# A change to a kernel

A Trainium2 kernel in raw Bass. Each change is traced through the code before it is run; then its result is given, and at the end why.

## The inputs

From the reference program:

~~~python
D_MODEL = 1024
BATCH = 1
SEQ = 256
DEPTH = 2
GRID_W = 64
CTX_LEN = 256
BLOCK = 128
ROPE_BASE = 10000.0
EPS = 1e-6
NEG_INF = -1e30
DA_HEADS = 4
DA_DIM = 32
DA_VDIM = 2 * DA_DIM
HY_WIDTH = 256
HY_SHORT = 3
HY_BANDS = 16
HY_EMB = 1 + 2 * HY_BANDS
HY_FF = 64
HY_SHIFT = 0.05
HY_FAST_DECAY = 0.3
HY_SLOW_DECAY = 1.5
HY_TARGET = 1e-2
WA_HEADS = 4
WA_KV_HEADS = 2
WA_GROUP = WA_HEADS // WA_KV_HEADS
WA_DIM = 64
WINDOW = 128
CF_WIDTH = 256
CF_TAPS = 31
N_BRANCH = 4
BRANCH_W = 256
N_GROUPS = 4
EXP_PER_GROUP = 4
N_EXPERTS = N_GROUPS * EXP_PER_GROUP
TOP_K = 2
D_EXPERT = 512
MOE_BLOCK = 256
OFF_A = 0
W_A = 4 * DA_HEADS * DA_DIM + DA_HEADS * DA_VDIM
OFF_B = OFF_A + W_A
W_B = 3 * HY_WIDTH
OFF_C = OFF_B + W_B
W_C = (WA_HEADS + 2 * WA_KV_HEADS) * WA_DIM
OFF_D = OFF_C + W_C
W_D = 2 * CF_WIDTH
OFF_G = OFF_D + W_D
D_IN = OFF_G + N_BRANCH * D_MODEL
kernel_name = 'hybrid_diffusion_trunk'
~~~

The reference program's inputs, by name, type and shape:

~~~text
x: float32 [1, 256, 1024]
c: float32 [1, 1024]
ctx: float32 [1, 256, 1024]
c_ctx: float32 [1024]
w_mod: float32 [2, 1024, 6144]
b_mod: float32 [2, 6144]
norm1_g: float32 [2, 1024]
norm2_g: float32 [2, 1024]
w_in: float32 [2, 1024, 6656]
b_gate: float32 [2, 4096]
da_qn: float32 [2, 32]
da_kn: float32 [2, 32]
da_lam: float32 [2, 4, 32]
da_subln: float32 [2, 64]
hy_conv_w: float32 [2, 3, 768]
hy_conv_b: float32 [2, 768]
hf_w1: float32 [2, 33, 64]
hf_b1: float32 [2, 64]
hf_w2: float32 [2, 64, 64]
hf_b2: float32 [2, 64]
hf_w3: float32 [2, 64, 64]
hf_b3: float32 [2, 64]
hf_w4: float32 [2, 64, 512]
hf_freq: float32 [2, 64]
hy_bias: float32 [2, 256]
wa_qn: float32 [2, 64]
wa_kn: float32 [2, 64]
wa_sink: float32 [2, 4]
cf_dw_w: float32 [2, 31, 256]
cf_dw_b: float32 [2, 256]
cf_ln_g: float32 [2, 256]
cf_ln_b: float32 [2, 256]
w_branch: float32 [2, 4, 256, 1024]
w_out: float32 [2, 1024, 1024]
w_rg: float32 [2, 1024, 4]
b_rg: float32 [2, 4]
w_re: float32 [2, 1024, 16]
b_re: float32 [2, 16]
w1: float32 [2, 16, 1024, 512]
w3: float32 [2, 16, 1024, 512]
w2: float32 [2, 16, 512, 1024]
~~~

## The kernel

This version passes the check below. Parts that the changes do not touch are left out, as marked.

~~~python
import math
from contextlib import ExitStack
import concourse.bass as bass
from concourse import mybir
import numpy as np
ALU = mybir.AluOpType
ACT = mybir.ActivationFunctionType
AX = mybir.AxisListType
F32 = mybir.dt.float32
I32 = mybir.dt.int32
U32 = mybir.dt.uint32
BF16 = mybir.dt.bfloat16
P = 128
D = 1024
KD = D // P
DEPTH = 2
SEQ = 256
# ... lines 18 to 24 left out
FE = 512
# ... lines 26 to 31 left out
WCH = 4096
SCRATCH = 8192
W_ZD, W_ZB, W_ZAQ, W_ZAK, W_ZC, W_GATE, N_WIN = 0, 2, 5, 6, 8, 10, 26
# ... lines 35 to 39 left out
NC = 195
R_QN, R_KN, R_WQ, R_WK, R_BR, R_SINK, R_LAM = 0, 32, 64, 128, 192, 212, 216
NR = 344
# ... lines 43 to 49 left out
def constants():
# ... lines 51 to 76 left out
    win = np.exp(-tl.astype(f) * deltas[None].astype(f)) + 0.05
    win2 = np.concatenate([win, win], 1)
# ... lines 79 to 81 left out
    def rope(d):
        qd = d // 4
        inv = 10000.0 ** (-np.arange(qd, dtype=f) / qd)
        row, col = np.arange(SEQ) // 64, np.arange(SEQ) % 64
        c, s = [], []
        for pos in (row, col):
# ... lines 88 to 96 left out
    cc, sc = rope(64)
    rank = np.tile(np.arange(4, 0, -1.0), (P, 1))
    before = (i[:, None] < i[None]) / 256.0
# ... lines 100 to 105 left out
    parts = dict(ident=np.eye(P), feat=featT, win=tiles(win2), mean=np.full((P, P), 1 / 256), dft=tiles(dft),
                 idft=tiles(idft), mask=mask.reshape(P, -1),
                 cosa=ca, sina=sa, cosc=cc, sinc=sc, rank=rank, before=before, expert=expert, token=token, slot=slot, heads=heads, quarter=quarter)
# ... lines 109 to 115 left out
FILTER_AT, REST_AT = CONST_AT["win"][0], CONST_AT["idft"][0]
# ... lines 117 to 144 left out
def mod_steps(l, chunks):
    out = []
    for c in chunks:
        out += [("T", ("mod", l, c)), ("S", ("modrow", l, c))]
        out += [("T", ("modT", l, c)), ("V", ("modcol", l, c))]
    return out
def turned_mod(l, ch):
    return ch >= 4 if l == 0 else ch not in (4, 5)
def modv_steps(l, ch):
    return [("V", ("modv", l, ch, b, v)) for b in range(4) for v in range(mod_streams(l, ch))]
def mod_streams(l, ch):
    return 1 if l == DEPTH - 1 and ch >= 4 else 2
def mod_ready(l, ch):
    return modv_steps(l, ch)[-1][1] if turned_mod(l, ch) else ("modcol", l, ch)
def spreader(ch):
    return "V" if ch < 6 else "S"
# ... lines 161 to 163 left out
def filter_groups(l):
    net = [[("T", ("hf", l, n)), ("V", ("hfarg", l, n)), ("S", ("hfsin", l, n))] for n in (1, 2, 3)]
    net += [[("T", ("hf4", l, i)), ("V", ("hfwin", l, i)), ("S", ("hfsq", l, i))] for i in range(2)]
    spectrum = [[("T", ("fnorm", l)), ("V", ("fnorms", l))]]
    spectrum += [[("T", ("fdft", l, m)), ("S", ("fdftout", l, m))] for m in range(4)]
    return net, spectrum
def kept_busy(l, where, n):
    return [("T", ("busy", l, where, n))] if n else []
def norm_steps(l, n, tiles):
    out = [("S", ("sq", l, n, t)) for t in tiles]
    out += [("V", ("rstd", l, n, tiles[0], tiles[-1] + 1))]
    out += [("V", ("scale", l, n, t)) for t in tiles]
    return out
def modulated_half(l, n, half):
    out = [("V", ("modfin", l, n, half))]
    for k in range(4 * half, 4 * half + 4):
        out += [("T", ("hT", l, n, k)), ("V" if k % 2 else "S", ("hTout", l, n, k))]
    return out
def modulated_steps(l, n):
    return modulated_half(l, n, 0) + modulated_half(l, n, 1)
def turned_pairs(l, s):
    return [[("T", ("hTpair", l, k, s)), ("V" if k % 2 else "S", ("hTpairout", l, k, s))] for k in range(KD // 2)]
def boundary_steps(l):
# ... lines 187 to 191 left out
    o += [("V", ("scale", l + 1, 1, t)) for t in range(2)]
    for pair, mix in zip(turned_pairs(l + 1, 0), mixes[5:] + [[]]):
        o += mix[1:] + pair
    return o + [("V", ("xup2", l, t)) for t in (2, 3)] + [("S", ("sq", l + 1, 1, t)) for t in (2, 3)]
def context_steps(l):
    o = [("V", ("rstd", l, 1, 2, 4))] + [("V", ("scale", l, 1, t)) for t in (2, 3)]
    return o + [g for pair in turned_pairs(l, 1) for g in pair]
def layer_order(l):
    tt = live(l)
    pads = [("V", ("pads", l)), ("S", ("lamexp", l)), ("V", ("lam", l))]
    if l == 0:
# ... lines 203 to 213 stand in the diff
    zb = [[("T", ("zB", l, j)), ("S", ("zBout", l, j))] for j in range(6)]
    zc_ = [[("T", ("zC", l, t)), ("S", ("zCout", l, t))] for t in range(TILES)]
    hyconv = [[("V", ("hyconv", l, j))] for j in range(6)]
# ... lines 217 to 224 stand in the diff
    for i in range(2):
        o += [("T", ("vxT", l, i)), ("S", ("vxTout", l, i))]
    o += cfconv[1, 1] + zc_[2] + dft[0] + dft[1] + dft[2] + dft[3]
    o += [("T", ("lnmean", l)), ("V", ("xc", l)), ("S", ("xcsq", l)), ("V", ("spec", l))] + zc_[3]
    o += [("T", ("lnvar", l))]
    for j in range(2):
        o += [("T", ("idft", l, j)), ("V", ("hyout", l, j))]
    o += [("V", ("lnv", l)), ("S", ("lntanh", l)), ("V", ("lnout", l))]
    def gate_groups(bi, first):
        out = []
        for j in range(KD):
            out += [[("T", ("gate", l, bi, j)), ("S", ("gtanh", l, bi, j))],
                    [("T", ("br", l, bi, j)), ("V", ("gmul", l, bi, j))]
                    + ([] if first else [("P", ("gadd", l, bi, j))])]
# ... lines 239 to 262 left out
    def attention(b, products, passes, behind):
# ... lines 264 to 267 left out
        for n, two in enumerate(pairs):
            out += [("T", ("s" + b, l, t, h, q)) for t, h in two for q in range(2 if b == "A" else 1)]
            normed = ended if b == "A" else []
# ... lines 271 to 278 left out
            out += [s for t in normed for s in (("T", ("yM", l, t)), ("V", ("yrA", l, t)))]
# ... lines 280 to 283 left out
            out += [s for t in normed for s in (("T", ("yR", l, t)), ("V", ("ynA", l, t)))]
# ... lines 285 to 301 left out
    net, spectrum = filter_groups(l + 1) if l + 1 < DEPTH else ([], [])
    last_gates = last_gates[1:]
    n = len(last_gates) if l == 0 else len(last_gates) // 2
    o += merge(spread(last_gates[:n], turned(behind)) + last_gates[n:], net)
    o += gate_steps(l, (4, 5))
    for t in range(tt):
        for hf in range(2):
            o += [("T", ("wo", l, t, hf))]
            if t == hf == 0 and spectrum:
                o += spectrum[0]
# ... lines 312 to 316 left out
    o += [g[0] for g in spectrum[1:]]
    o += [("V", ("scale", l, 2, t)) for t in range(tt - 1)]
    normed = norm_steps(l, 2, [tt - 1])
    o += kept_busy(l, "norm", 0 if with_side(l) else 5)
    o += normed[:1] + [g[1] for g in spectrum[1:]] + normed[1:] + modulated_steps(l, 2)
# ... lines 322 to 326 left out
    o += kept_busy(l, "rank", 2 if with_side(l) else 3)
    o += [("T", ("rank", l)), ("V", ("slots", l))] + gate_steps(l, (10, 11))
# ... lines 329 to 331 left out
    o += kept_busy(l, "list", 1)
    if with_side(l):
        o += [("V", ("sideslots", l)), ("T", ("sidelist", l)), ("V", ("sidelist", l))]
        o += kept_busy(l, "sidelist", 3)
# ... lines 336 to 341 left out
    o += [("V", ("rows", l))]
    o += [("T", ("experts", l)), ("S", ("experts", l)), ("V", ("experts", l)), ("P", ("experts", l))]
    o += [("V", ("diag", l))] if with_side(l) else []
    if l + 1 < DEPTH:
        one, two = mod_steps(l + 1, [4]), mod_steps(l + 1, [5])
        o += kept_busy(l, "boundary", 2)
        o += one[:2] + two[:2] + one[2:] + two[2:]
        o += kept_busy(l, "gather", 4)
# ... lines 350 to 356 left out
def chunks_of(name):
    kind, l, rest = name[0], name[1], name[2:]
    if kind == "mod":
        return [("wmod", l, rest[0], half) for half in range(2)]
    if kind == "modv":
        return [("wmod", l, rest[0], rest[1] // 2)]
    if kind in ("zD", "zDrest"):
        return [("win", l, W_ZD + rest[0] // 2)]
    if kind == "zB":
        return [("win", l, W_ZB + rest[0] // 2)]
    if kind == "zAq":
        return [("win", l, W_ZAQ)]
    if kind in ("zAk", "zC"):
        return [("win", l, {"zAk": W_ZAK, "zC": W_ZC}[kind] + half) for half in range(2)]
    if kind == "gate":
        return [("win", l, W_GATE + 4 * rest[0] + rest[1] // 2)]
# ... lines 373 to 379 left out
ORDER = [("S", ("silu", 0))] + [s for l in range(DEPTH) for s in layer_order(l)]
STEPS = {e: [n for x, n in ORDER if x == e] for e in "TVSP"}
COUNT = {e: {n: i + 1 for i, n in enumerate(STEPS[e])} for e in "TVSP"}
def places_of(chunk):
    return 2 if chunk[0] in ("w1", "w3", "w2", "wout") else 1
def plan_ring():
    users = [(i, e, n) for i, (e, n) in enumerate(ORDER) if e == "T" or n[0] == "modv"]
    first, last = {}, {}
    for i, e, n in users:
        for c in chunks_of(n):
            first.setdefault(c, i)
            last[c] = (i, e, n)
    chunks = list(first)
# ... lines 393 to 395 left out
    held, places, before = [None] * RING, [], []
    for i, c in enumerate(chunks):
# ... lines 398 to 400 left out
        assert until[p] < first[c], c
        p *= n
        places.append(p)
        before.append([h for h in dict.fromkeys(held[p:p + n]) if h is not None])
# ... lines 405 to 411 left out
FIRST_WIN = {l: next(name for name, _ in CHUNKS if name[:2] == ("win", l)) for l in range(DEPTH)}
# ... lines 413 to 415 left out
def readers(name):
    kind, l, rest = name[0], name[1], name[2:]
    one = {"mod": ("S", "modrow"), "modT": ("V", "modcol"),
# ... lines 419 to 428 left out
    if kind in one:
# ... lines 430 to 437 left out
    if kind == "hT":
        return [("V" if rest[1] % 2 else "S", ("hTout", l, *rest))]
    if kind in ("zD", "zDrest"):
        return [("S" if rest[0] >= 2 else "V", ("zDout", l, *rest))]
    if kind in ("sA", "sC"):
# ... lines 443 to 446 left out
def plan_banks():
    bank, earlier, last_in, held, at = {}, {}, {}, set(), 0
    for name in STEPS["T"]:
        if name[0] == "zDrest":
            bank[name] = bank["zD", *name[1:]]
# ... lines 452 to 458 left out
        if ("zDrest", *name[1:]) in COUNT["T"] and name[0] == "zD":
# ... lines 460 to 465 left out
def projected(l, j):
    return ("zD" if l else "zDrest", l, j)
# ... lines 468 to 473 left out
def build_trunk(nc, xin, ccol, crows, const, cols, rows, hfw, wr, wmod, win, wbr, wout, w1, w3, w2, out):
    with ExitStack() as ctx:
        def sb(name, shape, dt=F32):
            return ctx.enter_context(nc.sbuf_tensor(name, shape, dt))
        def sem(name):
            return ctx.enter_context(nc.semaphore(name))
        x = sb("x", [P, TILES, D])
        hT = sb("hT", [P, KD, 512])
        con = sb("con", [P, NCONST])
        col = sb("col", [P, DEPTH, NC])
        row = sb("row", [P, NR * DEPTH])
        hw = sb("hw", [64, HF_COLS])
        wrt = sb("wrt", [P, DEPTH, KD, 32])
        cc = sb("cc", [P, KD * 32])
        ring = sb("ring", [P, RING, PLACE_COLS])
        crow = sb("crow", [P, 2, D])
# ... lines 490 to 501 left out
        ct = gtmp[:, 0, 0:KD * 32]
        mr = sb("mr", [P, 2, 512])
        side_act, side_up_part = mr[0:HALF, 0, :], mr[0:HALF, 1, :]
        mod = sb("mod", [P, DEPTH, 6, KD, 2])
# ... lines 506 to 535 left out
        zb = part(m, 0, 2, 2, 258)
# ... lines 537 to 604 left out
        y2 = hT[:, :, :].rearrange("p k n -> p (k n)").rearrange("p (t d) -> p t d", t=4)
# ... lines 606 to 618 left out
        ident = c("ident")
        dft_c = c("dft").rearrange("p (a b) -> p a b", a=2)
        idft_c = c("idft").rearrange("p (a b) -> p a b", a=4)
        win_c = c("win").rearrange("p (a b) -> p a b", a=2)
        mask_c = c("mask").rearrange("p (a b) -> p a b", a=2)
        def rowp(l, at, n):
            return row[:, l * NR + at:l * NR + at + n]
        def streams(l):
            return live(l) // 2
        def bank(name):
            return ps[:, bank_of(name), :]
# ... lines 630 to 641 stand in the diff
        chunk_landed = [sem(f"chunk_landed{i}") for i in range(RING)]
        out_stored = sem("out_stored")
        list_cleared = sem("list_cleared")
        h2_stored = sem("h2_stored")
        list_scattered = [sem(f"list_scattered{l}") for l in range(DEPTH)]
        waited = sem("waited")
        nyquist = sem("nyquist")
        no_sine = sem("no_sine")
        tokens_gathered = sem("tokens_gathered")
        tokens_turned = sem("tokens_turned")
        rows_spread = sem("rows_spread")
# ... lines 653 to 701 left out
        done_of = {"T": tensor_done, "V": vector_done, "S": scalar_done, "P": pool_done}
        def tensor(*name):
            return COUNT["T"][name]
        def vector(*name):
            return COUNT["V"][name]
        def scalar(*name):
            return COUNT["S"][name]
        def pool(*name):
            return COUNT["P"][name]
# ... lines 711 to 715 left out
        odd_at = {"w1": n_[:, 0:WCH], "w3": hT[:, :, :].rearrange("p k n -> p (k n)"), "w2": wide[:, :]}
# ... lines 717 to 719 left out
        early = {
# ... lines 721 to 723 left out
            ("w3", 0): [(part(m, 8200, 3, 512), "attention"), (fourths(c("win")), "attention"),
                        (con[:, CONST_AT["mask"][0]:CONST_AT["mask"][0] + 512].unsqueeze(1), "attention"),
                        (part(m, 1280, 1, 512), "attention"), (mr[:, 1:2, :], "attention")],
            ("w3", 1): [(row[:, 0:512].unsqueeze(1), "branches"), (part(n_, 4096, 1, 512), "branches"), (spare[:, :, :], "branches"),
# ... lines 728 to 750 left out
        def assignments(eng, l):
            eng.wait_ge(vector_done, vector("rows", l))
# ... lines 753 to 763 left out
        def _(sp):
            source = {"wmod": wmod, "win": win, "wbr": wbr, "wout": wout}
# ... lines 766 to 781 left out
                    sp.dma_start(odd_at[of], experts_weights[w][1, 2 * e + two]).then_inc(odd_landed[of], 16)
                else:
                    sp.dma_start(chunk((of, 1)), experts_weights[w][1, 2 * e + two])\
                      .then_inc(chunk_landed[PLACE[CHUNK_AT[(of, 1)]]], 16)
            def load_last_columns(half, signal):
                for matrix in LAST_W2:
                    k = 0
                    for ap, _ in early[HOMES[TURN[matrix] % len(HOMES)][1]]:
                        n = ap.shape[1]
                        sp.dma_start(ap[:, half:n:2, :],
                                     fourths(w2[1, 2 * (PAIRS - 1) + matrix[2]])[:, k + half:k + n:2, :]).then_inc(signal, 16)
                        k += n
# ... lines 794 to 801 stand in the diff
                    sp.dma_start(odd_at["w1"], w1[1, 1]).then_inc(odd_landed["w1"], 16)
                    load_early(("w3", 0), ("w3", 1, 0), "attention")
                for b in BEFORE[i]:
                    old, (engine, last) = CHUNKS[b]
                    if old[0] in experts_weights:
                        counted = PAIRS if with_side(old[1]) else (old[1] + 1) * PAIRS
                        sp.wait_ge(last_reader(old[0], old[1]), counted)
                    else:
                        sp.wait_ge(done_of[engine], COUNT[engine][last])
                place = chunk(name)
                here = chunk_landed[PLACE[i]]
                if name[0] in experts_weights:
# ... lines 814 to 869 left out
                                    sp.wait_ge(more_stored[l], b * (16 * NE) + e * 16 + 16)
                                sp.sem_inc(waited, 1)
                    continue
                if name == FIRST_WIN[1]:
                    sp.wait_ge(y_gathered[live(0) - 1], 32)
                if name[0] == "wmod":
                    src = source[name[0]][name[1], name[2]][:, PLACE_COLS * name[3]:PLACE_COLS * (name[3] + 1)]
                else:
                    src = source[name[0]][name[1], name[2]]
                sp.dma_start(place, src).then_inc(here, 16)
                if name == LAST_WOUT:
                    sp.wait_ge(tensor_done, tensor("br", 1, 2, KD - 1))
# ... lines 882 to 890 stand in the diff
                    sp.dma_start(wrt[:], wr).then_inc(router_landed, 16)
                    sp.dma_start(crow[:], crows).then_inc(crow_landed, 16)
                if name == ("wbr", 1, 3):
                    sp.wait_ge(tensor_done, tensor("idft", 1, 1))
                    load_early(("w1", 0), ("w1", 1, 0), "context")
                if name == ("wbr", 0, 2):
                    sp.wait_ge(tensor_done, tensor("hf4", 0, 1))
                    sp.dma_start(hw[:], hfw[1]).then_inc(hfw_landed, 16)
            for t in range(2):
                for half in range(2):
                    at = slice(half * 512, half * 512 + 512)
# ... lines 902 to 905 left out
        def _(pe):
            seen = set()
            def use(name):
                if name not in seen:
                    seen.add(name)
                    i = CHUNK_AT[name]
                    pe.wait_ge(chunk_landed[PLACE[i]], landed(name))
            pe.wait_ge(ident_landed, 16)
            for n, name in enumerate(STEPS["T"]):
                kind, l, rest = name[0], name[1], name[2:]
                W = 128 * live(l)
                b = bank(name)
                if EARLIER.get(name):
                    for e, r in readers(EARLIER[name]):
# ... lines 920 to 927 stand in the diff
                        g = 32 * (k % 4)
                        last = pe.matmul(b[g:g + 32, :], cc[:, 32 * k:32 * k + 32], chunk3(part_of, 4)[:, k % 4, :],
                                         start=(k < 4), stop=(k >= 4), skip_group_check=True)
                    last.then_inc(tensor_done, 1)
                elif kind == "modT":
                    pe.wait_ge(scalar_done, scalar("modrow", l, *rest))
                    for j in range(4):
                        last = pe.transpose(b[:, j * P:(j + 1) * P], mr[:, rest[0] % 2, j * P:(j + 1) * P], ident)
                    last.then_inc(tensor_done, 1)
                elif kind == "busy":
                    _, n_products = rest
# ... lines 939 to 941 left out
                elif kind == "modB":
                    ch, v = rest
                    pe.wait_ge(vector_done, vector(*mod_ready(l, ch)))
                    for k in range(4):
                        gate = mod[:, l, ch // 2, ch % 2 * 4 + k, v:v + 1]
                        last = pe.transpose(b[:, k * P:(k + 1) * P], gate.broadcast_to([P, P]), ident)
                    last.then_inc(tensor_done, 1)
                elif kind == "hT":
                    nn, k = rest
                    T = TILES if nn == 1 else live(l)
                    for t in range(T):
                        pe.wait_ge(vector_done, vector("scale", l, nn, t))
# ... lines 954 to 956 left out
                elif kind == "hTpair":
                    k2, s_ = rest
                    for half in range(2):
                        k = 2 * k2 + half
                        for t in (2 * s_, 2 * s_ + 1):
                            pe.wait_ge(vector_done, vector("scale", l, 1, t))
                            at = half * 256 + (t % 2) * P
                            last = pe.matmul(b[:, at:at + P], x[:, t, k * P:(k + 1) * P], scales[:, t, :],
                                             start=True, stop=True, skip_group_check=True)
                    last.then_inc(tensor_done, 1)
                elif kind in ("zD", "zDrest", "zB", "gate"):
                    (cn,) = chunks_of(name)
                    jj = rest[-1] % 2
                    use(cn)
                    w = chunk3(cn)
                    k0, k1 = (4 if kind == "zDrest" else 0), (4 if kind == "zD" and l == 0 else KD)
# ... lines 973 to 982 stand in the diff
                elif kind in ("zAq", "zAk", "zC"):
                    (t,) = rest
                    parts = chunks_of(name)
                    if l and t >= 2:
                        pe.wait_ge(scalar_done, scalar("hTpairout", l, KD // 2 - 2, 1))
                        pe.wait_ge(vector_done, vector("hTpairout", l, KD // 2 - 1, 1))
                    wid = 256 if kind == "zAq" or (kind == "zC" and t >= live(l)) else 512
                    ks = KD // len(parts)
                    for k in range(KD):
                        use(parts[k // ks])
                        last = pe.matmul(b[:, 0:wid], hT[:, k, t * P:(t + 1) * P], chunk3(parts[k // ks], ks)[:, k % ks, 0:wid],
# ... lines 994 to 1032 left out
                elif kind in ("lnmean", "lnvar"):
                    if kind == "lnmean":
                        pe.wait_ge(vector_done, vector("cfconv", l, 1, 1))
# ... lines 1036 to 1171 left out
                elif kind == "lg":
                    pe.wait_ge(router_landed, 16)
                    pe.wait_ge(scalar_done, scalar("hTout", l, 2, KD - 2))
                    pe.wait_ge(vector_done, vector("hTout", l, 2, KD - 1))
                    for k in range(KD):
                        g = 32 * (k % 4)
                        last = pe.matmul(b[g:g + 32, 0:W], wrt[:, l, k, :], hT[:, k, 0:W],
# ... lines 1179 to 1185 left out
                elif kind == "hb":
                    t, half = rest
                    for j in range(4):
                        last = pe.transpose(b[:, j * P:(j + 1) * P], hT[:, 4 * half + j, t * P:(t + 1) * P], ident)
# ... lines 1190 to 1216 left out
                elif kind == "experts":
                    for q in range(1, BANKS):
                        for e_, r in readers(STEPS["T"][n - q]):
                            pe.wait_ge(done_of[e_], COUNT[e_][r])
# ... lines 1221 to 1227 left out
                    first = {w: landed((w, l)) for w in ("w1", "w3", "w2")}
                    def weights_landed(w, e):
                        for two in range(2):
# ... lines 1231 to 1236 left out
                            else:
                                pe.wait_ge(place[w], first[w] + e * 16)
# ... lines 1239 to 1284 left out
                    def mix_block(first, last_, signal=True):
                        for t in range(live(l)):
                            for half in range(2):
                                last = pe.matmul(ps[:, 4 + 2 * t + half, :], mixing[:, t, :],
                                                 ysb[:, half * 512:(half + 1) * 512], start=first, stop=last_,
# ... lines 1290 to 1340 left out
                    def down(e):
# ... lines 1342 to 1354 left out
                        if side:
                            pe.wait_ge(side_uT_ready, e + 1)
                            low, high = slice(0, FE), slice(FE, D)
                            four_quarters(7, side_uT, [(wd, 0, 0, low), (wd2, 0, SIDE, low), (wd, 0, 0, high),
                                                       (wd2, 0, SIDE, high)]).then_inc(side_down_done, 1)
# ... lines 1360 to 1432 left out
        def _(act):
            act.wait_ge(cond_landed, 16)
            for n, name in enumerate(STEPS["S"]):
# ... lines 1436 to 1439 left out
                if kind == "silu":
                    last = act.activation(ct, cc[:], ACT.Tanh, scale=0.5)
                    last.then_inc(scalar_done, 1)
                elif kind == "ctanh":
                    act.wait_ge(crow_landed, 16)
                    last = act.activation(wide[:, 0:2 * D], crow[:, :, :].rearrange("p s n -> p (s n)"), ACT.Tanh, scale=0.5)
                    last.then_inc(scalar_done, 1)
                elif kind == "lamexp":
                    act.wait_ge(vector_done, vector("pads", l))
                    last = act.activation(lamt[:, 66:68], lamt[:, 64:66], ACT.Exp)
                    last.then_inc(scalar_done, 1)
                elif kind == "modrow":
                    act.wait_ge(tensor_done, tensor("mod", l, *rest))
                    last = act.activation(mr[:, rest[0] % 2, :], bank(("mod", l, *rest)), ACT.Copy)
                    last.then_inc(scalar_done, 1)
                elif kind == "lgrow":
                    act.wait_ge(tensor_done, tensor("lg", l))
                    last = act.activation(mr[:, 0, 0:W], bank(("lg", l))[:, 0:W], ACT.Copy)
                    last.then_inc(scalar_done, 1)
                elif kind == "sq":
                    nn, t = rest
                    squares = xn[:, t, :]
                    if nn == 2:
                        act.wait_ge(vector_done, vector("xup", l, t, 1))
                        squares = gth[:, :, :].rearrange("p a n -> p (a n)")
# ... lines 1465 to 1471 stand in the diff
                    nn, k = rest
                    act.wait_ge(tensor_done, tensor("hT", l, *rest))
                    act.wait_ge(vector_done, vector("modfin", l, nn, k // 4))
                    for s in range(2 if nn == 1 else streams(l)):
                        h = slice(256 * s, 256 * s + 256)
                        last = act.activation(hT[:, k, h], bank(("hT", l, *rest))[:, h], ACT.Identity,
                                              bias=mod[:, l, 3 * nn - 3, k, s:s + 1], scale=amp[:, k, s:s + 1])
                    last.then_inc(scalar_done, 1)
                elif kind == "hTpairout":
                    k2, s_ = rest
                    act.wait_ge(tensor_done, tensor("hTpair", l, k2, s_))
                    act.wait_ge(vector_done, vector("modfin", l, 1, k2 // 2))
                    b = bank(("hTpair", l, k2, s_))
                    for half in range(2):
                        k = 2 * k2 + half
                        last = act.activation(hT[:, k, 256 * s_:256 * s_ + 256], b[:, half * 256:half * 256 + 256], ACT.Identity,
                                              bias=mod[:, l, 0, k, s_:s_ + 1], scale=amp[:, k, s_:s_ + 1])
                    last.then_inc(scalar_done, 1)
                elif kind == "zDout":
                    (j,) = rest
                    act.wait_ge(tensor_done, tensor(*projected(l, j)))
                    last = act.activation(thd[:, j - 2, 0:W], bank(("zD", l, j))[:, 0:W], ACT.Tanh, scale=0.5)
                    last.then_inc(scalar_done, 1)
                elif kind == "zBout":
                    (j,) = rest
                    act.wait_ge(tensor_done, tensor("zB", l, j))
                    act.wait_ge(vector_done, vector(*(("hyconv", l, j - 2) if j >= 2 else ("pads", l))))
                    last = act.activation(zb[:, j % 2, 0:streams(l), 1:257],
# ... lines 1500 to 1512 left out
                elif kind == "fdftout":
# ... lines 1514 to 1521 left out
                    if j == 2:
                        last.then_inc(no_sine, 1)
                        act.wait_ge(no_sine, l + 1)
                        last = act.activation(fs[0:1, 2, :], b[0:1, 0:256], ACT.Copy, scale=0.0)
# ... lines 1526 to 1530 left out
                elif kind == "lntanh":
                    act.wait_ge(vector_done, vector("lnv", l))
                    last = act.activation(thd[:, :, 0:W], cv[:, :, 0:W], ACT.Tanh, scale=0.5)
# ... lines 1534 to 1544 left out
                elif kind == "gtanh":
                    bi, j = rest
                    act.wait_ge(tensor_done, tensor("gate", l, bi, j))
                    i = COUNT["V"][("gmul", l, bi, j)]
# ... lines 1549 to 1551 left out
                    last = act.activation(gth[:, g % 2, 0:W], bank(("gate", l, bi, j))[:, 0:W], ACT.Tanh,
                                          bias=hbg[:, bi * 8 + j:bi * 8 + j + 1], scale=0.5)
# ... lines 1554 to 1582 left out
                elif kind in ("exA", "exC"):
# ... lines 1584 to 1590 left out
                    for q in range(2 if kind == "exA" else 1):
                        last = act.activation(ee[unit % 3][:, q, 0:nk], bank(("s" + kind[2], l, t, h, q))[:, 0:nk], ACT.Exp,
                                              bias=nm[:, i, q:q + 1], scale=(32 if kind == "exA" else 64) ** -0.5,
# ... lines 1594 to 1617 left out
                elif kind == "modgate":
                    ch, st = rest
                    act.wait_ge(tensor_done, tensor("modB", l, ch, st))
                    act.wait_ge(vector_done, vector("xup", l, live(l) - 1, 1))
                    last = act.activation(gbc[:, st, (ch % 2) * 512:(ch % 2 + 1) * 512], bank(("modB", l, ch, st)), ACT.Copy)
# ... lines 1623 to 1655 left out
                elif kind == "experts":
# ... lines 1657 to 1669 left out
                    def tanh(e):
# ... lines 1671 to 1673 left out
                        act.activation(eth, ps[:, 2, :], ACT.Tanh, scale=0.5).then_inc(tanh_ready, 1)
                    def side_parts(e):
# ... lines 1676 to 1680 left out
                        act.activation(side_act, side_gate, ACT.Tanh, scale=0.5).then_inc(side_tanh, 1)
# ... lines 1682 to 1723 left out
                    with act.If(count > room(l)):
                        with act.Fori(0, more_blocks(l) * NE) as n_block:
                            act.wait_ge(more_tensor[l], n_block * (4 if side else 5) + 2)
                            act.activation(eth, ps[:, 2, :], ACT.Tanh, scale=0.5).then_inc(more_scalar[l], 1)
# ... lines 1728 to 1731 left out
        def _(gp):
            gm = [s for s in STEPS["V"] if s[0] == "gmul"]
            gp.wait_ge(vector_done, vector("pads", 0))
# ... lines 1735 to 1855 left out
        def _(v):
# ... lines 1857 to 1875 left out
            def link(ins):
                links[0] += 1
                ins.then_inc(vector_chain, 1)
                v.wait_ge(vector_chain, links[0])
# ... lines 1880 to 1935 left out
                    out = at_rank[:, q * TILES:q * TILES + live(l), columns].rearrange("p t (two r) -> p t two r", two=2)
                    shape = [P, live(l), 2, n_ranks]
                    table = c("slot")[:, ranks_from:ranks_from + n_ranks].unsqueeze(1).unsqueeze(1).broadcast_to(shape)
                    rank = place_rank[:, q, 0:live(l)].unsqueeze(2).unsqueeze(2).broadcast_to(shape)
                    last = v.tensor_tensor(out, table, rank, ALU.is_equal)
                return last
            gm = [s for s in STEPS["V"] if s[0] == "gmul"]
            v.wait_ge(cond_landed, 16)
            for n, name in enumerate(STEPS["V"]):
                kind, l, rest = name[0], name[1], name[2:]
                tt = live(l)
# ... lines 1947 to 1964 stand in the diff
                    link(v.tensor_tensor(prod, lam[:, :, 0, :], lam[:, :, 1, :], ALU.mult))
                    last = v.tensor_reduce(lamt[:, 64:66], prod, AX.X, ALU.add)
                    last.then_inc(vector_done, 1)
                elif kind == "lam":
                    v.wait_ge(scalar_done, scalar("lamexp", l))
                    lam0 = 0.8 - 0.6 * math.exp(-0.3 * l)
                    link(v.tensor_tensor(nlam[:, 0:1], lamt[:, 67:68], lamt[:, 66:67], ALU.subtract))
                    last = v.tensor_scalar(nlam[:, 1:2], nlam[:, 0:1], -lam0, None, ALU.add)
                    last.then_inc(vector_done, 1)
                elif kind == "modcol":
                    (ch,) = rest
                    v.wait_ge(tensor_done, tensor("modT", l, ch))
                    k0 = (ch % 2) * 4
                    src = bank(("modT", l, ch)).rearrange("p (j g r) -> p j r g", g=4, r=32)[:, :, 0:2, :]
                    link(v.tensor_reduce(modt[:], src, AX.X, ALU.add))
                    bm = col[:, l, C_BMOD + ch * 4:C_BMOD + ch * 4 + 4].unsqueeze(2).broadcast_to([P, 4, 2])
                    last = v.tensor_tensor(mod[:, l, ch // 2, k0:k0 + 4, :], modt[:], bm, ALU.add)
                    last.then_inc(vector_done, 1)
                elif kind == "crow":
                    v.wait_ge(scalar_done, scalar("ctanh", 0))
                    for s in range(2):
                        last = v.scalar_tensor_tensor(out=crow[:, s, :], in0=wide[:, s * D:(s + 1) * D], scalar=1.0,
                                                      in1=crow[:, s, :], op0=ALU.add, op1=ALU.mult)
                    last.then_inc(vector_done, 1)
                elif kind == "modv":
                    ch, block_, s = rest
                    cn = ("wmod", l, ch, block_ // 2)
                    v.wait_ge(chunk_landed[PLACE[CHUNK_AT[cn]]], landed(cn))
                    k0 = (ch % 2) * 4
                    last = v.scalar_tensor_tensor(out=spare[:, 0, :].bitcast(BF16), in0=chunk3(cn, 2)[:, block_ % 2, :],
                                                  scalar=0.5, in1=crow[:, s, :], op0=ALU.mult, op1=ALU.mult,
                                                  accum_out=mod[:, l, ch // 2, k0 + block_, s:s + 1])
                    if (block_, s) == (3, mod_streams(l, ch) - 1):
                        link(last)
                        chosen = mod[:, l, ch // 2, k0:k0 + 4, 0:s + 1]
                        bm = col[:, l, C_BMOD + ch * 4:C_BMOD + ch * 4 + 4].unsqueeze(2).broadcast_to([P, 4, s + 1])
                        last = v.tensor_tensor(chosen, chosen, bm, ALU.add)
                    last.then_inc(vector_done, 1)
                elif kind == "modgate":
                    ch, s = rest
                    v.wait_ge(tensor_done, tensor("modB", l, ch, s))
                    last = v.tensor_copy(gbc[:, s, (ch % 2) * 512:(ch % 2 + 1) * 512], bank(("modB", l, ch, s)))
                    last.then_inc(vector_done, 1)
                elif kind == "modfin":
                    nn, half = rest
                    ks, at = slice(4 * half, 4 * half + 4), (C_N1, C_N2)[nn - 1] + 4 * half
                    ns = 2 if nn == 1 else streams(l)
                    g = col[:, l, at:at + 4].unsqueeze(2).broadcast_to([P, 4, ns])
                    last = v.scalar_tensor_tensor(out=amp[:, ks, 0:ns], in0=mod[:, l, 3 * nn - 2, ks, 0:ns], scalar=1.0, in1=g,
                                                  op0=ALU.add, op1=ALU.mult)
                    last.then_inc(vector_done, 1)
                elif kind == "rstd":
                    nn, t0, t1 = rest
                    v.wait_ge(scalar_done, scalar("sq", l, nn, t1 - 1))
# ... lines 2019 to 2021 left out
                elif kind == "scale":
                    nn, t = rest
                    last = v.tensor_scalar(scales[:, t, :], ident, small[:, 0, t:t + 1], None, ALU.mult)
                    last.then_inc(vector_done, 1)
                elif kind == "hTpairout":
# ... lines 2027 to 2029 left out
                    for half in range(2):
                        k = 2 * k2 + half
                        last = v.tensor_scalar(hT[:, k, 256 * s_:256 * s_ + 256], b[:, half * 256:half * 256 + 256],
                                               amp[:, k, s_:s_ + 1], mod[:, l, 0, k, s_:s_ + 1], ALU.mult, ALU.add)
                    last.then_inc(vector_done, 1)
                elif kind == "hTout":
                    nn, k = rest
                    v.wait_ge(tensor_done, tensor("hT", l, *rest))
                    for s in range(2 if nn == 1 else streams(l)):
                        h = slice(256 * s, 256 * s + 256)
                        last = v.tensor_scalar(hT[:, k, h], bank(("hT", l, *rest))[:, h], amp[:, k, s:s + 1],
                                               mod[:, l, 3 * nn - 3, k, s:s + 1], ALU.mult, ALU.add)
                    last.then_inc(vector_done, 1)
                elif kind == "zDout":
# ... lines 2044 to 2048 left out
                    last = v.tensor_tensor(ud[:, j, 0:streams(l), PAD:PAD + 256], s3(sqd[:, j, :]),
                                           s3(bank(("zD", l, j))), ALU.mult)
                    last.then_inc(vector_done, 1)
                elif kind == "hyconv":
# ... lines 2053 to 2056 left out
                    w = lambda k: col[:, l, C_HYW + k * 6 + j:C_HYW + k * 6 + j + 1]
                    link(v.tensor_scalar(o, zb[:, j % 2, 0:ns, 0:256], w(0), col[:, l, C_HYB + j:C_HYB + j + 1],
                                         ALU.mult, ALU.add))
                    link(v.scalar_tensor_tensor(out=o, in0=zb[:, j % 2, 0:ns, 1:257], scalar=w(1), in1=o,
                                                op0=ALU.mult, op1=ALU.add))
                    last = v.scalar_tensor_tensor(out=o, in0=zb[:, j % 2, 0:ns, 2:258], scalar=w(2), in1=o,
# ... lines 2063 to 2069 left out
                elif kind == "cfconv":
                    j, half = rest
                    ns = streams(l)
                    o = cv[:, j, 0:W].rearrange("p (s n) -> p s n", n=256)
                    w = lambda k: col[:, l, C_CFW + k * 2 + j:C_CFW + k * 2 + j + 1]
                    if half == 0:
                        link(v.tensor_scalar(o, ud[:, j, 0:ns, 0:256], w(0), col[:, l, C_CFB + j:C_CFB + j + 1],
                                             ALU.mult, ALU.add))
                    taps = range(1, TAPS // 2) if half == 0 else range(TAPS // 2, TAPS)
                    for k in taps:
                        last = v.scalar_tensor_tensor(out=o, in0=ud[:, j, 0:ns, k:k + 256], scalar=w(k), in1=o,
                                                      op0=ALU.mult, op1=ALU.add)
                        if k < taps[-1]:
                            link(last)
# ... lines 2084 to 2089 stand in the diff
                                         col[0:64, l, C_HF + 3:C_HF + 4], ALU.add, ALU.mult))
                    link(v.tensor_scalar(kk, a, 1.0 / TWO_PI, MAGIC, ALU.mult, ALU.add))
                    link(v.tensor_scalar(kk, kk, MAGIC, None, ALU.subtract))
                    link(v.scalar_tensor_tensor(out=a, in0=kk, scalar=-PI_HI, in1=a, op0=ALU.mult, op1=ALU.add))
                    link(v.scalar_tensor_tensor(out=a, in0=kk, scalar=-PI_LO, in1=a, op0=ALU.mult, op1=ALU.add))
                    last = v.tensor_scalar(a, a, SIN_MAX, -SIN_MAX, ALU.min, ALU.max)
                    last.then_inc(vector_done, 1)
                elif kind == "hfwin":
                    (i,) = rest
                    v.wait_ge(filter_landed, 16)
                    v.wait_ge(tensor_done, tensor("hf4", l, i))
                    last = v.tensor_tensor(hf[:, i, :], bank(("hf4", l, i)), win_c[:, i, :], ALU.mult)
# ... lines 2102 to 2115 left out
                elif kind == "lnv":
# ... lines 2117 to 2120 left out
                    for j in range(2):
                        link(v.tensor_tensor(cv[:, j, 0:W], cv[:, j, 0:W], rsd[:, 0, 0:W], ALU.mult))
                        last = v.tensor_scalar(cv[:, j, 0:W], cv[:, j, 0:W], col[:, l, C_LNG + j:C_LNG + j + 1],
                                               col[:, l, C_LNB + j:C_LNB + j + 1], ALU.mult, ALU.add)
# ... lines 2125 to 2130 left out
                elif kind == "spec":
# ... lines 2132 to 2136 left out
                    for f in range(2):
                        A, B, C = (fs[:, q, :].unsqueeze(1).broadcast_to([P, ns, 256]) for q in (f, 2 + f, 1 if f else 4))
# ... lines 2139 to 2148 left out
                elif kind == "hyout":
# ... lines 2150 to 2155 left out
                    link(v.scalar_tensor_tensor(out=S3(o), in0=hu[:, 4 + j, 0:ns, :],
                                                scalar=col[:, l, C_HYBIAS + j:C_HYBIAS + j + 1], in1=S3(o),
# ... lines 2158 to 2160 left out
                elif kind == "gmul":
# ... lines 2162 to 2166 left out
                    if g >= 2 and ("gadd", *gm[g - 2][1:]) in COUNT["P"]:
# ... lines 2168 to 2255 left out
                elif kind == "ynA":
                    (t,) = rest
                    v.wait_ge(tensor_done, tensor("yR", l, t))
                    last = v.scalar_tensor_tensor(out=yT[:, 0, :, t * P:(t + 1) * P], in0=yn.rearrange("p (j n) -> p j n", n=P),
                                                  scalar=col[:, l, C_SUB:C_SUB + 1], op0=ALU.mult, op1=ALU.mult,
# ... lines 2261 to 2376 left out
                elif kind == "rows":
# ... lines 2378 to 2555 left out
def kernel(**inputs):
# ... lines 2557 to 2568 left out
    arrays["xin"] = tok.reshape(TILES, P, D).transpose(1, 0, 2)
    cc = _np.zeros((P, KD, 32), _np.float32)
    cc[:, :, 0] = chan(I["c"][0])
    cc[:, :, 1] = chan(I["c_ctx"])
    arrays["ccol"] = cc.reshape(P, -1)
# ... lines 2574 to 2576 left out
    cols = _np.zeros((P, DEPTH, NC), _np.float32)
    rows = _np.zeros((DEPTH, NR), _np.float32)
# ... lines 2579 to 2581 left out
    wmod = _np.zeros((DEPTH, 12, P, WCH), _np.float32)
    wbr = _np.zeros((DEPTH, 4, P, 2 * D), _np.float32)
    wout = _np.zeros((DEPTH, 2, P, WCH), _np.float32)
    for l in range(DEPTH):
        q = cols[:, l]
# ... lines 2587 to 2602 left out
        rows[l, R_QN:R_QN + 32] = I["da_qn"][l]
        rows[l, R_KN:R_KN + 32] = I["da_kn"][l]
        rows[l, R_WQ:R_WQ + 64] = I["wa_qn"][l]
        rows[l, R_WK:R_WK + 64] = I["wa_kn"][l]
        rows[l, R_BR:R_BR + 4] = I["b_rg"][l]
        rows[l, R_BR + 4:R_BR + 20] = I["b_re"][l]
        rows[l, R_SINK:R_SINK + 4] = I["wa_sink"][l]
        rows[l, R_LAM:R_LAM + 128] = I["da_lam"][l].reshape(-1)
# ... lines 2611 to 2621 left out
        for at, piece in ((W_ZD, wd), (W_ZB, wb), (W_ZAQ, wq), (W_GATE, wg)):
# ... lines 2623 to 2627 left out
        for i in range(12):
            of = I["w_mod"][l][:, i * 512:(i + 1) * 512]
            wmod[l, i] = tiles(of.T if turned_mod(l, i) else of)
# ... lines 2631 to 2634 left out
    arrays["cols"], arrays["hfw"] = cols, hfw
    arrays["rows"] = _np.broadcast_to(rows.reshape(1, -1), (P, DEPTH * NR))
    arrays["wr"] = wr
    arrays["wmod"], arrays["win"], arrays["wbr"], arrays["wout"] = wmod, winc, wbr, wout
# ... lines 2639 to 2649 left out
~~~

## The check

Each version is built for the chip and then run in the instruction-level simulator with its race detector on. The run must end, and the outputs must be finite and agree with the reference within bounds. A version can fail by a data race, a semaphore race, a deadlock, NaN or inf, wrong values, a read of memory that it has not written, or a refusal by the build. The simulator fills memory that was never written with NaN and refuses most reads of bytes that still belong to an earlier tile. The race detector takes semaphore waits and drains, with what follows from them, as order. Queue order serves between TensorE's matmuls and transposes, except in the row-tile case below; on another engine it does not order a compute instruction's write after an earlier compute instruction's read, whatever the distance. It also counts as data races, when nothing orders them, two engines on one PSUM bank and 32-partition quadrant, reads included; two matmuls from different row tiles of one tiling mode into one bank and quadrant; and two Pool instructions in which different Q7 cores both read or both write the same 16 partitions, the cores being counted from each operand's start partition. A wait on an engine's compute instruction covers its earlier compute instructions. Most reads of SBUF or PSUM bytes last written under another tensor's name are refused, padding included.

## Change 1, to the kernel above

~~~diff
--- before.py
+++ after.py
@@ -203,11 +203,14 @@
         net, spectrum = filter_groups(l)
         first = [mod_steps(l, [c]) for c in range(4)]
         squares, normed = norm_steps(l, 1, range(TILES))[:TILES], norm_steps(l, 1, range(TILES))[TILES:]
-        o = pads + net[0] + first[0][:2] + net[1] + first[0][2:] + squares[:2] + net[2] + squares[2:] + normed
-        o += first[2][:2] + net[3] + first[2][2:] + modulated_half(l, 1, 0) + net[4]
-        o += [("T", ("zD", l, 2))] + first[1][:2] + [("T", ("zD", l, 0))] + spectrum[0] + first[1][2:]
-        o += [("T", ("zD", l, 3))] + first[3][:2] + spectrum[1] + [("T", ("zD", l, 1))] + spectrum[2] + first[3][2:]
-        o += modulated_half(l, 1, 1) + spectrum[3] + spectrum[4]
+        low, high = modulated_half(l, 1, 0), modulated_half(l, 1, 1)
+        hT_low, out_low = [g for g in low if g[1][0] == "hT"], [g for g in low if g[1][0] == "hTout"]
+        o = [("V", ("cond", l))] + net[0] + squares[:3] + kept_busy(l, "start", 10) + net[1] + squares[3:]
+        o += kept_busy(l, "scale", 3) + net[2][:1] + normed + net[2][1:]
+        o += first[2][:2] + hT_low[:1] + first[2][2:] + low[:1] + hT_low[1:2] + first[0][:2] + hT_low[2:3] + first[0][2:]
+        o += out_low[:2] + hT_low[3:] + out_low[2:]
+        o += [("T", ("zD", l, 0))] + pads + net[3] + [("T", ("zD", l, 1))] + first[1][:2] + net[4]
+        o += first[1][2:] + [("T", ("zD", l, 2))] + first[3][:2] + [("T", ("zD", l, 3))] + first[3][2:] + high
     else:
         o = pads
     zd = {j: [("T", ("zD" if l else "zDrest", l, j)), ("S" if j >= 2 else "V", ("zDout", l, j))] for j in range(4)}
@@ -217,8 +220,10 @@
     cfconv = {(j, h): [("V", ("cfconv", l, j, h))] for j in range(2) for h in range(2)}
     dft = [[("T", ("dft", l, f)), ("S", ("dftout", l, f))] for f in range(4)]
     if l == 0:
-        o += [("S", ("ctanh", 0)), ("V", ("crow", 0))]
-    o += zd[2] + zd[0] + zd[3] + zd[1] + (context_steps(l) if l else []) + zb[0] + cfconv[0, 0] + zb[1] + hyconv[0] + hyconv[1]
+        o += zd[2] + zd[0] + zd[3] + zd[1] + spectrum[0] + zb[0] + spectrum[1] + spectrum[2]
+        o += cfconv[0, 0] + zb[1] + spectrum[3] + spectrum[4] + [("S", ("ctanh", 0)), ("V", ("crow", 0))] + hyconv[0] + hyconv[1]
+    else:
+        o += zd[2] + zd[0] + zd[3] + zd[1] + context_steps(l) + zb[0] + cfconv[0, 0] + zb[1] + hyconv[0] + hyconv[1]
     o += zb[2] + cfconv[0, 1] + zb[3] + hyconv[2] + hyconv[3] + zb[4]
     o += zb[5] + cfconv[1, 0] + zc_[0] + hyconv[4] + hyconv[5]
     o += [("V", ("vx", l))] + zc_[1]
@@ -630,12 +635,13 @@
         tensor_done, vector_done, scalar_done, pool_done = (
             sem("tensor_done"), sem("vector_done"), sem("scalar_done"), sem("pool_done"))
         vector_chain = sem("vector_chain")
-        params_landed = sem("params_landed")
+        col_landed = sem("col_landed")
+        row_landed = sem("row_landed")
         cond_landed = sem("cond_landed")
         ident_landed = sem("ident_landed")
         filter_landed = sem("filter_landed")
         router_landed = sem("router_landed")
-        x_landed = sem("x_landed")
+        x_landed = [sem(f"x_landed{i}") for i in range(2)]
         hfw_landed = sem("hfw_landed")
         crow_landed = sem("crow_landed")
         const_landed = sem("const_landed")
@@ -794,8 +800,9 @@
             sp.dma_start(cc[:], ccol).then_inc(cond_landed, 16)
             sp.dma_start(hw[:], hfw[0]).then_inc(hfw_landed, 16)
             sp.dma_start(con[:, 0:FILTER_AT], const[:, 0:FILTER_AT]).then_inc(ident_landed, 16)
-            sp.dma_start(col[:], cols).then_inc(params_landed, 16)
-            sp.dma_start(row[:], rows).then_inc(params_landed, 16)
+            sp.dma_start(col[:], cols).then_inc(col_landed, 16)
+            for i in range(2):
+                sp.dma_start(x[:, 2 * i:2 * i + 2, :], xin[:, 2 * i:2 * i + 2, :]).then_inc(x_landed[i], 16)
             for i, (name, _) in enumerate(CHUNKS):
                 if i == BEHIND_SCORES:
                     sp.wait_ge(tensor_done, tensor("yC", 1, live(1) - 1))
@@ -882,9 +889,8 @@
                     sp.wait_ge(vector_done, vector(*mod_ready(1, 11)))
                     load_early(("w1", 1), ("w1", 1, 1), "branches")
                     load_early(("w3", 1), ("w3", 1, 1), "branches")
-                if name == ("wmod", 0, 0, 1):
-                    sp.dma_start(x[:], xin).then_inc(x_landed, 16)
-                if name == ("wmod", 0, 2, 1):
+                if name == ("win", 0, W_ZD):
+                    sp.dma_start(row[:], rows).then_inc(row_landed, 16)
                     sp.dma_start(con[:, FILTER_AT:REST_AT], const[:, FILTER_AT:REST_AT]).then_inc(filter_landed, 16)
                 if name == ("win", 0, W_ZB):
                     sp.dma_start(con[:, REST_AT:NCONST], const[:, REST_AT:NCONST]).then_inc(const_landed, 16)
@@ -920,8 +926,8 @@
                         pe.wait_ge(done_of[e], COUNT[e][r])
                 if kind == "mod":
                     (ch,) = rest
-                    if ("mod", l, ch) == ("mod", 0, 0):
-                        pe.wait_ge(vector_done, COUNT["V"][("pads", 0)])
+                    if ("mod", l, ch) == ("mod", 0, 2):
+                        pe.wait_ge(vector_done, vector("cond", 0))
                     for k in range(KD):
                         part_of = ("wmod", l, ch, k // 4)
                         use(part_of)
@@ -973,10 +979,15 @@
                     if l:
                         pe.wait_ge(scalar_done, scalar("hTpairout", l, KD // 2 - 2, 0))
                         pe.wait_ge(vector_done, vector("hTpairout", l, KD // 2 - 1, 0))
-                    else:
+                    elif kind != "zD":
                         pe.wait_ge(scalar_done, scalar("hTout", l, 1, k1 - 2))
                         pe.wait_ge(vector_done, vector("hTout", l, 1, k1 - 1))
                     for k in range(k0, k1):
+                        if kind == "zD" and not l:
+                            if k % 2:
+                                pe.wait_ge(vector_done, vector("hTout", l, 1, k))
+                            else:
+                                pe.wait_ge(scalar_done, scalar("hTout", l, 1, k))
                         last = pe.matmul(b[:, 0:W], w[:, k, jj * P:(jj + 1) * P], hT[:, k, 0:W],
                                          start=(k == 0), stop=(k == KD - 1))
                     last.then_inc(tensor_done, 1)
@@ -1465,7 +1476,7 @@
                     elif l:
                         act.wait_ge(vector_done, vector("xup2", l - 1, t))
                     else:
-                        act.wait_ge(x_landed, 16)
+                        act.wait_ge(x_landed[t // 2], 16)
                     last = act.activation(squares, x[:, t, :], ACT.Square, accum_out=ss[:, t:t + 1])
                     last.then_inc(scalar_done, 1)
                 elif kind == "hTout":
@@ -1947,18 +1958,20 @@
                 W = 128 * tt
                 if n:
                     v.wait_ge(vector_done, n)
-                if kind == "pads":
+                if kind == "cond":
+                    v.wait_ge(scalar_done, scalar("silu", 0))
+                    link(v.scalar_tensor_tensor(out=ct, in0=ct, scalar=1.0, in1=cc[:], op0=ALU.add, op1=ALU.mult))
+                    last = v.tensor_scalar(cc[:], ct, 0.5, None, ALU.mult)
+                    last.then_inc(vector_done, 1)
+                elif kind == "pads":
                     if l:
                         v.wait_ge(tensor_done, tensor("experts", l - 1))
                         v.wait_ge(pool_done, pool("experts", l - 1))
                     else:
-                        v.wait_ge(scalar_done, scalar("silu", 0))
-                        link(v.scalar_tensor_tensor(out=ct, in0=ct, scalar=1.0, in1=cc[:], op0=ALU.add, op1=ALU.mult))
-                        link(v.tensor_scalar(cc[:], ct, 0.5, None, ALU.mult))
                         link(v.memset(zero[:], 0.0))
                     link(v.memset(m[:, 0:1032], 0.0))
                     link(v.memset(n_[:, 0:1144], 0.0))
-                    v.wait_ge(params_landed, 16 * 2)
+                    v.wait_ge(row_landed, 16)
                     link(v.tensor_scalar(hbg[:], col[:, l, C_BGATE:C_BGATE + 32], 0.5, None, ALU.mult))
                     lam = rowp(l, R_LAM, 128).rearrange("p (a b n) -> p a b n", a=2, b=2)
                     prod = lamt[:, 0:64].rearrange("p (a n) -> p a n", a=2)
@@ -2084,6 +2097,8 @@
                     last.then_inc(vector_done, 1)
                 elif kind == "hfarg":
                     (i,) = rest
+                    if not l and i == 1:
+                        v.wait_ge(col_landed, 16)
                     v.wait_ge(tensor_done, tensor("hf", l, i))
                     a, kk = hfarg[0:64, :], hfk[0:64, :]
                     link(v.tensor_scalar(a, bank(("hf", l, i))[0:64, 0:256], col[0:64, l, C_HF + i - 1:C_HF + i],
~~~

### Trace

1. Hunks, in order.
- `layer_order`, l = 0: new order of mod, hT, zD, filter and pads steps; new `cond`, two `busy` steps, `low` split into `hT_low`, `out_low` and `low[:1]` (modfin).
- Second hunk: spectrum groups and ctanh/crow move behind zD and zB work.
- Semaphores: `params_landed` becomes `col_landed` and `row_landed`; `x_landed` becomes a pair.
- SP: col and x are loaded before the chunks; row and the filter constants load after chunk `("win", 0, W_ZD)`.
- PE: the first mod is now ("mod", 0, 2) and waits on `cond`; zD at l = 0 waits per k.
- ACT: `sq` waits on `x_landed[t // 2]`.
- DVE: `cond` is split from `pads`; pads waits on `row_landed`; `hfarg` 1 waits on `col_landed`.

2. Is cc ready for the first mod? `cond` waits on `silu`, then rewrites ct and cc with a `link` between. The T order at l = 0 has mod 2, mod 0, mod 1, mod 3. Mod 2 waits `vector("cond", 0)`, and the later ones follow it on PE. Closed by that wait.

3. Is col landed before each reader? The Vector order is cond, then hfarg 1, which waits `col_landed` 16. Every later Vector read of col (modcol, modfin and pads among them) comes after that wait. The sole printed increment is one DMA of 16, so the value cannot be met by parts of two transfers. This holds.

4. Is row covered? Pads waits `row_landed` 16 before `rowp(l, R_LAM, 128)`. The row DMA is issued once W_ZD is issued, fifth in first-use order: two halves of mod 2, two of mod 0, then W_ZD. Its load depends on nothing behind pads in the printed lines, so no cycle appears. RING's value is left out.

5. x in halves: tiles 0 and 1 wait `x_landed[0]`, tiles 2 and 3 wait `x_landed[1]`. Each semaphore has one DMA of 16. The transposing hT matmuls wait for `scale`, behind rstd, behind the last sq. Scalar waited for both halves by then. Closed.

6. zD at l = 0 runs k = 0..3: k = 0 and 2 wait on Scalar's hTout, k = 1 and 3 on Vector's. Parity matches `"V" if k % 2 else "S"`. zDrest still waits k1 - 2 = 6 and k1 - 1 = 7. Its group opens at `start=(k == 0)` in zD and closes in zDrest, in the bank that plan_banks takes over. No fault there.

7. Now the low half written out. After normed and `net[2][1:]` the list is:
T mod 2, S modrow 2, T hT 0, T modT 2, V modcol 2, V modfin half 0, T hT 1, T mod 0, S modrow 0, T hT 2, T modT 0, V modcol 0, S hTout 0, V hTout 1, T hT 3, S hTout 2, V hTout 3.
modfin reads `mod[:, l, 3 * nn - 2, ks, 0:ns]`, index 1, columns 0..3, which is chunk 2 (2 // 2 = 1). Modcol 2 precedes it on Vector, and each Vector step waits `vector_done` n. So amp is right.

8. Which mod values does hTout read? Scalar uses `bias=mod[:, l, 3 * nn - 3, k, s:s + 1]`. With nn = 1 this is index 0, and k = 0..3 is chunk 0, written by modcol 0 in `mod[:, l, ch // 2, k0:k0 + 4, :]`. Does Scalar wait for modcol 0? Its printed waits are `tensor("hT", l, *rest)` and `vector("modfin", l, nn, k // 4)`. In the old order chunk 0 was finished by `first[0][2:]` before modfin, so the modfin wait also covered modcol 0. In the new order modfin comes before modcol 0, and that wait covers only modcol 2.

9. Can another wait supply the order? For hTout 0 the Tensor step is hT 0, ahead of modT 0, so its count says nothing about modT 0. Scalar's preceding step is modrow 0, whose one printed wait is on mod 0, and modT 0 itself waits for modrow 0. Thus modcol 0 starts only after modrow 0 plus four transposes, while Scalar can go straight from modrow 0 to hTout 0. For hTout 2, hT 2 also stands before modT 0 on PE. Lines 1436 to 1439 of the Scalar loop are left out; the diff does not change them. No printed wait joins hTout 0 or 2 to modcol 0. The Trainium skill's overview says engines have their own instruction streams and synchronize only through semaphores. The read on ACT and the write on DVE of mod[:, 0, 0, 0..3, :] are therefore unordered. On a likely schedule the read even comes first and sees bytes never written.

10. Do the Vector readers, hTout 1 and 3, share the problem? Modcol 0 is earlier on Vector and each step waits for `vector_done` n, so those are ordered.

11. The high half: `first[1][2:]` and `first[3][2:]` both precede `high`, whose first element is modfin half 1. That wait covers modcol 1 and modcol 3, so hTout 4 and 6 are sound. The fault is confined to the low half.

12. Moved pads: the memsets of m[:, 0:1032] and n_[:, 0:1144] now follow the filter net's first three stages. Their printed user zb is written by zBout, which waits on `("pads", l)` for j < 2. Filter buffer placement is left out. The `busy` operand lines 939 to 941 are left out as well, so whether the early busy steps read landed constants stays open.

13. ctanh writes wide after zB 1, and its only printed wait is `crow_landed`. The aliases of wide are partly unprinted, and crow follows through `scalar("ctanh", 0)`. Nothing printed faults.

14. Weighing: the missing order between ACT's hTout 0 and 2 and DVE's modcol 0 exists on every schedule. NaN from unwritten bias bytes is a consequence of the same race and depends on timing. The forecast is a data race on mod, reported at or near the first hTout of layer 0.

Verdict before the run: it fails with a data race (chance of passing: 5 in 100).

### Result

The version read memory that it had not written, or went out of bounds.

~~~text
RuntimeError: Attempt to read data for sbuf tensor mod (id: 20) accessed memory that's uninitialized
~~~

## Trying a fix

Step 8 found this fault. The message names tensor `mod` (id: 20) and gives no line; it fits ACT's `hTout` 0 reading its bias before `modcol` 0 writes it, since `modfin` now comes first. ACT needs its own wait for the shift's chunk, `6 * nn - 6 + k // 4`.

~~~diff
--- before.py
+++ after.py
@@ -1483,4 +1483,5 @@
                     nn, k = rest
                     act.wait_ge(tensor_done, tensor("hT", l, *rest))
+                    act.wait_ge(vector_done, vector(*mod_ready(l, 6 * nn - 6 + k // 4)))
                     act.wait_ge(vector_done, vector("modfin", l, nn, k // 4))
                     for s in range(2 if nn == 1 else streams(l)):
~~~

For `hTout` 0 and 2 the new count is `modcol` 0, which covers both the bias write and the earlier `modfin`. It adds no cycle: `modT` 0 needs only `modrow` 0, which Scalar runs before `hTout` 0. For `nn` 2 the count names the last `modv` of chunks 6 and 7, likely already ahead of `modfin`. The remaining risk is a second fault among left-out aliases, touched by the moved `pads`, spectrum or `ctanh` steps. Chance of passing: 77 in 100.

The patched version passed the check.

The pass confirms the missing order at `hTout` and shows no second fault behind it; the patched version was not run on a chip. The patch cures the fault. Scalar's `hTout` 0 and 2 no longer overlap `modcol` 0, and the waits for `nn` 2 and the high half were not tested alone. By the printed order, moving `low[:1]` behind `first[0][2:]` would also do (not run). "`modT` 0 needs only `modrow` 0" is false: `modT` 0 is queued behind `hT` 2 on PE; that no cycle arose is shown by the run, not by that sentence. The order of `modv` and `modfin` was a guess at left-out lines.

## Why change 1 failed

A wait on an engine's compute instruction covers its earlier compute instructions, and no later one; that is the check's own rule. Before the change `first[0][2:]` stood ahead of `modulated_half(l, 1, 0)`, so the modfin count also stood for the shift. A chip would be harmed whenever Scalar gets there first: the Trainium skill's overview says engines synchronize only through semaphores, so stale SBUF bytes would become the bias (not run).

The trace in hindsight. The verdict was right that the version fails and which order is missing, but it named the wrong kind of failure, a data race. Step 9 even said that the read "comes first and sees bytes never written". Step 14 ranked the data race first because the missing order "exists on every schedule", and called the unwritten read timing dependent.

Two points were not checked. The symptom of the early read was taken to be NaN, although the check lists a read of unwritten memory as its own failure. And step 14 left the early read to timing, although step 9 had called it likely and the printed order favours it: after `modrow` 0, the path to the write in `modcol` 0 holds at least two semaphore waits, four transposes and Vector's reduction, while `hTout` 0 needs an hT product queued before `mod` 0 and a modfin that does not depend on chunk 0. In layer 0, chunk 0 has only `modcol` 0 as writer, so nothing had filled those bytes earlier.

Steps 12 and 13 left items open. The patched version leaves those places as they were and passed, so the check found no fault there.

To carry over. When a reordering moves a step whose semaphore count stood in for an earlier producer, list every operand of the waiting instruction, bias included, and find its writer's count. If the late write is the first one to those bytes and the reader's path is shorter, expect a read of unwritten memory ahead of a race report.
